# A change to a kernel

A Trainium2 kernel in raw Bass. Each change is traced through the code before it is run; then its result is given, and at the end why.

## The inputs

From the reference program:

~~~python
D_MODEL = 1024
BATCH = 1
SEQ = 512
DEPTH = 1
NSA_HEADS = 8
NSA_KV_HEADS = 2
NSA_HEAD_DIM = 64
NSA_GROUP = NSA_HEADS // NSA_KV_HEADS
NSA_WIDTH = NSA_HEADS * NSA_HEAD_DIM
CMP_BLOCK = 32
CMP_STRIDE = 16
SLC_BLOCK = 64
SLC_TOPK = 16
WINDOW = 512
Q_BLOCK = 128
FORCE_SCORE = 1e4
NEG_INF = -1e30
RWKV_HEADS = 8
RWKV_HEAD_DIM = 64
RWKV_WIDTH = RWKV_HEADS * RWKV_HEAD_DIM
DECAY_RANK = 64
ICLR_RANK = 64
VRES_RANK = 32
GATE_RANK = 128
LNX_EPS = 1e-5 * RWKV_HEAD_DIM
D_FF = 2816
CONV_WIDTH = 3
EPS = 1e-6
NSA_Q_COLS = NSA_WIDTH
NSA_KV_COLS = NSA_KV_HEADS * NSA_HEAD_DIM
NSA_GATE_COLS = NSA_HEADS * 3
RWKV_SPLITS = (RWKV_WIDTH, RWKV_WIDTH, RWKV_WIDTH, DECAY_RANK, ICLR_RANK, GATE_RANK)
RWKV_COLS = sum(RWKV_SPLITS)
MERGE_COLS = 2 * D_MODEL
IN_SPLITS = (NSA_Q_COLS, NSA_KV_COLS, NSA_KV_COLS, NSA_KV_COLS, NSA_KV_COLS, NSA_KV_COLS, NSA_KV_COLS, NSA_GATE_COLS, RWKV_COLS, MERGE_COLS)
IN_COLS = sum(IN_SPLITS)
DEPTH_2 = 2
N_MIXERS = 4
N_MOD = 9
def setup_inputs(seed=0):
    out = dict(first_inputs(seed))
    for name, value in second_inputs(seed + 1).items():
        if name != "x":
            out[name + "_2"] = value
    return out
def setup_inputs(seed=0):
    import zlib
    import numpy as np
    out = dict(_drawn_inputs(seed))
    spreads = {}
    factors = {'qk_gain': 5.349,
     'cmp_pe': 4.624,
     'rwkv_k_k': 5.445,
     'rwkv_ln_b': 8.0,
     'diff_lambda_2': 3.183,
     'diff_subln_g_2': 3.251}
    for name, (base, spread) in spreads.items():
        noise = np.random.default_rng([zlib.crc32(name.encode()), seed]).standard_normal(out[name].shape)
        drawn = base * np.exp(spread * noise) if base else spread * noise
        out[name] = __import__('jax').numpy.asarray(drawn.astype(out[name].dtype))
    for name, factor in factors.items():
        out[name] = (out[name] * factor).astype(out[name].dtype)
    return out
~~~

## The kernel

This version passes the check below. Parts that the changes do not touch are left out, as marked.

~~~python
from contextlib import ExitStack
import numpy as np
import concourse.bass as bass
from concourse import mybir
F32 = mybir.dt.float32
F32R = mybir.dt.float32r
I32 = mybir.dt.int32
ALU = mybir.AluOpType
ACT = mybir.ActivationFunctionType
AX = mybir.AxisListType
P = 128
S = 512
TT = S // P
D = 1024
KD = D // P
# ... lines 16 to 41 left out
for _name, _n in [("norm_mix", 8), ("norm_ffn", 8), ("final_g", 8), ("pool_scale", 8), ("subln", 1),
# ... lines 43 to 49 left out
for _name, _n in [("ident", 128), ("means", 128), ("pair", 128)]:
# ... lines 51 to 59 left out
RW_ACT_HEAD = ["kkq", "kstd", "sw", "a", "Ep", "En", "Em", "D", "g", "tokA", "tokV", "tokB", "tokK"]
RW_ACT_REST = ["+sw", "+a", "+kkq", "X0a", "X0b", "X1a", "T1a", "X1b", "T1b", "+kstd", "X2a", "T2a", "X2b", "T2b",
               "+Ep", "+En", "X3a", "T3a", "X3b", "T3b", "+Em", "+D", "X4a", "T4a", "X4b", "T4b", "+g", "T5a", "T5b",
# ... lines 63 to 118 left out
    return segments
def build(nc, A, out, first_block=True, second_block=True):
    seg = plan_stream(first_block, second_block)
    units = [(s, n) for s in seg.values() for n in range(len(s.shapes))]
    with ExitStack() as ctx:
        def sb(name, shape, dt=F32, on=ctx):
            return on.enter_context(nc.sbuf_tensor(name, shape, dt))
        def sem(name):
            return ctx.enter_context(nc.semaphore(name))
        cst = sb("cst", [P, NCST])
        vec = sb("vec", [P, NVEC])
# ... lines 130 to 135 stand in the diff
        w_hi = sb("w_hi", [P, 2, SLOT], F32R)
        w_lo = sb("w_lo", [P, 2, SLOT], F32R)
        norm_t = sb("norm_t", [P, 2, S])
        std = sb("std", [P, TT])
        warm_out = sb("warm_out", [P, 1])
        rstd = sb("rstd", [P, TT])
        rexp = sb("rexp", [P, 2, TT, P])
        if second_block:
            modv = sb("modv", [P, 2, 72])
            c_act = sb("c_act", [P, D])
            mod_w = sb("mod_w", [P, 2, D])
            mod_four = sb("mod_four", [P, 4])
            scales = sb("scales", [P, 2, 3, KD])
            gates = sb("gates", [P, 2, 3, KD])
            lam_in = sb("lam_in", [P, 4 * HD])
            lam_sum = sb("lam_sum", [P, 2])
            lam_exp = sb("lam_exp", [P, 2])
            neg_lam = sb("neg_lam", [P, 1])
            sub_gain = sb("sub_gain", [P, 1])
            nmax = sb("nmax", [P, 2, 2])
            coef = sb("coef", [P, 2, 8])
            ostd = sb("ostd", [P, DIFF_HEADS * TT])
            orstd = sb("orstd", [P, DIFF_HEADS * TT])
        ident, means = cst[:, 0:128], cst[:, 128:256]
        pair_ones = cst[:, 256:384]
        def v(name, n=0, count=1):
            return vec[:, VEC[name][0] + n:VEC[name][0] + n + count]
        psum = ctx.enter_context(nc.psum_tensor("psum", [P, 8, S], F32))
# ... lines 164 to 176 left out
        std_done = sem("std_done")
        warmed = sem("warmed")
        rstd_done = sem("rstd_done")
        rbc_done = sem("rbc_done")
        t_done = sem("t_done")
# ... lines 182 to 212 left out
        o_done = sem("o_done")
        osq_done = sem("osq_done")
        ossq_done = sem("ossq_done")
        ostd_done = sem("ostd_done")
        orstd_done = sem("orstd_done")
        obc_done = sem("obc_done")
        ovar_step = sem("ovar_step")
        ovar_done = sem("ovar_done")
        olo_pool = sem("olo_pool")
        qkhi_done = sem("qkhi_done")
        qklo_done = sem("qklo_done")
# ... lines 224 to 230 stand in the diff
            rw_pe, rw_act, rw_dve, rw_pool = sem("rw_pe"), sem("rw_act"), sem("rw_dve"), sem("rw_pool")
            nscore_done, nmask_done, nmax_done, nexp_done = sem("nscore_done"), sem("nmask_done"), sem("nmax_done"), sem("nexp_done")
            nscale_step, nturned, npt_done, npv_done, no_done = (sem("nscale_step"), sem("nturned"), sem("npt_done"),
                                                                 sem("npv_done"), sem("no_done"))
            zraw_done, zdiff_done, zm_done, zact_done, zset = (sem("zraw_done"), sem("zdiff_done"), sem("zm_done"),
                                                              sem("zact_done"), sem("zset"))
            vc_zero, rw_zero = sem("vc_zero"), sem("rw_zero")
            osplit_hi, osplit_lo = sem("osplit_hi"), sem("osplit_lo")
            sig_done, y_step, yhi_done, ylo_done = sem("sig_done"), sem("y_step"), sem("yhi_done"), sem("ylo_done")
        turned = sem("turned")
        out_copied = sem("out_copied")
        stored = sem("stored")
        def phase(*tensors):
            with ExitStack() as own:
                return [sb(n, shape, dt, own) for n, shape, dt in tensors]
        if first_block:
            mixer = ExitStack()
            o_nsa = sb("o_nsa", [P, 4, S], F32, mixer)
            def mixer_phase(*tensors):
                with ExitStack() as own:
                    return [sb(n, shape, dt, own) for n, shape, dt in tensors]
# ... lines 252 to 274 left out
            zm = sb("zm", [P, 14, S], F32, mixer)
# ... lines 276 to 302 left out
        x_tok, = phase(("x_tok", [P, TT, D], F32))
        _, hid_hi, hid_lo, s_buf, hid, taps = phase(
            ("apart_ffn", [P, APART], F32), ("hid_hi", [P, KF, S], F32R), ("hid_lo", [P, KF, S], F32R),
            ("s_buf", [P, 2, S], F32), ("hid", [P, 2, S], F32), ("taps", [P, 2, S], F32))
        z_tok, band = phase(("z_tok", [P, TT, D], F32), ("band", [P, 3, 4, P + 16], F32))
        qk_hi, qk_lo, v_tok, PT, es, ovar, raw_v = phase(
            ("qk_hi", [P, 2 * KD, S], F32R), ("qk_lo", [P, 2 * KD, S], F32R), ("v_tok", [P, TT, D], F32),
            ("PT", [P, 2, TT, S], F32), ("es", [P, DIFF_HEADS * TT, 2], F32), ("ovar", [P, DIFF_HEADS * TT], F32),
            ("raw_v", [P, 2, S], F32))
        rope, raw, turned_raw = PT[:, 0, 0:2], PT[:, 1, 0:2], PT[:, 1, 2:4]
        k_hi, q_hi, k_lo, q_lo = qk_hi[:, 0:KD], qk_hi[:, KD:], qk_lo[:, 0:KD], qk_lo[:, KD:]
        spare = c_act[:].rearrange("p (a s) -> p a s", a=2)
# ... lines 315 to 321 stand in the diff
            elif count > 1:
                with eng.Fori(start, start + count) as i:
                    body(i)
        def fixed(c, i):
            return (c + 4 * i, 0) if isinstance(i, int) else (c, i)
        def shape_of(c):
            s, n = units[c]
            return s.shapes[n]
        def slot(buf, c, kt, cols, ring):
            return buf[:, c % ring, 0:kt * cols].rearrange("p (k n) -> p k n", k=kt)
        def bank(c):
            return psum[:, c % 4, :]
# ... lines 334 to 341 left out
        NORM = {n: n - (0 if first_block else 2) for n in range(9)}
        POOLED = [1, 2, 3, 4, 5, 6, 7, 8]
        ADDS = KD - 2
        def sums_before(n_norm):
            return sum(1 if n in POOLED else KD for n in range(1, n_norm))
# ... lines 347 to 349 left out
        def adds_before(n_norm):
            return ADDS * POOLED.index(n_norm)
        ffns = ([0] if first_block else []) + ([1, 2, 3, 4] if second_block else [])
        last_norm = 8
        if not second_block:
            NORM[8] = 2
# ... lines 356 to 373 left out
        def _(sp):
            sp.dma_start(cst[:], A["cst"]).then_inc(cst_in, 16)
            for t in range(TT):
                sp.dma_start(x_tok[:, t], A["x"][t * P:(t + 1) * P, :]).then_inc(x_in[t], 16)
            sp.dma_start(vec[:], A["vec"]).then_inc(tables, 16)
            def load(c, i=0):
                c, i = fixed(c, i)
                kt, cols = shape_of(c)
                if not (isinstance(i, int) and c < NSTAGE):
                    sp.wait_ge(lo_done, c + 4 * i - NSTAGE + 1)
                sp.dma_start(stage[:, c % NSTAGE, 0:kt * cols], source(c, i)).then_inc(loaded[c % NSTAGE], 16)
            for s in seg.values():
                if s.name == "mix_in":
                    for n in range(NSTAGE):
                        load(s.first + n)
                    if second_block:
                        sp.dma_start(c_act[:], A["c"].to_broadcast([P, D])).then_inc(cond_in, 16)
                        sp.dma_start(lam_in[:], A["lam"].to_broadcast([P, 4 * HD])).then_inc(cond_in, 16)
                    for dst, src in ((w1_c, "cmp_w1"), (w2_c[:], "cmp_w2"), (cpe[:], "cmp_pe"), (tri[:], "tri"),
                                     (cadd[:], "cadd"), (cmul[:], "cmul")):
                        if dst is w1_c:
                            sp.wait_ge(turned, TT)
                            sp.wait_ge(sq_done, KD)
                        sp.dma_start(dst, A[src]).then_inc(ns_in, 16)
                    for n in range(NSTAGE, 17):
                        load(s.first + n)
                    sp.wait_ge(ns_pe, upto(NS_PE, "vw"))
                    for dst, src in ((low_up[:], "low_up"), (g_up[:], "g_up"), (rmask, "rmask"),
                                     (mask_in, "masks")):
                        sp.dma_start(dst, A[src]).then_inc(rw_in, 16)
                    for n in range(17, 27):
                        load(s.first + n)
                elif s.name.startswith("up"):
                    repeat(sp, 0, KF // 2, lambda i: [load(s.first + j, i) for j in range(4)])
                else:
                    for n in range(2 if s.name == "merge" else 0, len(s.shapes)):
                        if n == NSTAGE and s.name == "qkv":
                            sp.wait_ge(unit_done, s.first)
                            sp.dma_start(rope, A["rope"]).then_inc(tables, 16)
                        if s.name == "merge" and n == 2:
                            sp.wait_ge(rw_dve, upto(RW_DVE, ("o", PAIRS - 1)))
                        load(s.first + n)
                    if s.name == "pool":
# ... lines 417 to 423 stand in the diff
        @block.gpsimd
        def _(pool):
            pool.memset(eps[:, 0:1], EPS)
            pool.memset(eps[:, 1:2], LNX_EPS).then_inc(filled, 1)
            pool.memset(zero[:], 0.0).then_inc(filled, 1)
            def mod_load(t, slot):
                if not (isinstance(t, int) and t < 2):
                    pool.wait_ge(mod_done, t - 1)
                pool.dma_start(mod_w[:, slot], A["mod_w"][bass.ds(t, 1)].rearrange(
                    "a p n -> (a p) n")).then_inc(mod_in[slot], 16)
            def mod_loads(start, end):
# ... lines 435 to 440 left out
            def gather(n_norm, k):
                if 1 <= k <= ADDS:
                    at = adds_before(n_norm) + k
                    pool.wait_ge(sq_done, KD * NORM[n_norm] + k + 1)
# ... lines 445 to 448 left out
            def low_parts(n_norm):
                for k in range(1, KD, 2):
                    pool.wait_ge(hhi_done, KD * NORM[n_norm] + k + 1)
# ... lines 452 to 459 left out
            for p in range(PAIRS):
# ... lines 461 to 477 left out
                pool.wait_ge(rw_act, upto(RW_ACT, ("D", p)))
# ... lines 479 to 527 left out
        def _(act):
            def hi(c, i=0):
# ... lines 530 to 536 left out
                act.activation(w_hi[:, c % 2, 0:kt * cols], stage[:, c % NSTAGE, 0:kt * cols],
                               ACT.Copy).then_inc(hi_done, 1)
            def square(n_norm, k):
                at = KD * NORM[n_norm] + k
                act.wait_ge(x_ready, at + 1)
                if k >= 2 and n_norm in POOLED:
# ... lines 543 to 545 left out
                act.activation(sq(n_norm, k), xT[:, k], ACT.Square).then_inc(sq_done, 1)
# ... lines 547 to 552 left out
            def root(n_norm):
                if n_norm == 0:
                    act.wait_ge(sq_done, KD)
                    act.activation(std[:], ostd[:, 0:TT], ACT.Sqrt, bias=eps[:, 0:1], scale=1.0 / D).then_inc(std_done, 1)
                    return
                act.wait_ge(ssq_done, sums_before(n_norm + 1))
                act.activation(std[:], psum[:, 4, 0:TT], ACT.Sqrt, bias=eps[:, 0:1]).then_inc(std_done, 1)
# ... lines 560 to 562 left out
            def round_h(n_norm, shift, also={}):
                for k in range(KD):
                    for c in also.get(k, ()):
                        hi(c)
                    at = KD * NORM[n_norm] + k
                    act.wait_ge(t_done, at + 1)
                    if k % 2 and n_norm > 1:
# ... lines 570 to 572 left out
                        act.activation(h_hi[:, k], turn_t[k % 4], ACT.Copy).then_inc(hhi_done, 1)
                    else:
                        act.activation(h_hi[:, k], turn_t[k % 4], ACT.Identity, bias=shift(k)).then_inc(hhi_done, 1)
            def up(f):
                s, pairs = seg[f"up{f}"], PAIR[f]
                def body(i):
                    for q in range(2):
# ... lines 580 to 586 left out
                            act.activation(s_buf[:, q], bank(s.tile + 2 * q), ACT.Silu).then_inc(silu_done, 1)
                        hi(s.first + 2 * q + 3, i)
                        act.wait_ge(hid_done, p + 1)
                        act.activation(hid_hi[:, bass.ds(2 * i + q, 1), :].rearrange("p a n -> p (a n)"), hid[:, q],
                                       ACT.Copy).then_inc(hidhi_done, 1)
                for start, count in UP_RUNS[f]:
                    repeat(act, start, count, body)
            def down(f, n_norm):
                s = seg[f"down{f}"]
                for n in range(KD):
                    if n == 1:
                        warm(ACT.Sqrt)
# ... lines 599 to 604 stand in the diff
                    if n == 0:
                        warm(ACT.Sqrt)
                    hi(s.first + n + 2)
                    square(n_norm, n)
            act.wait_ge(filled, 2)
            warm(ACT.Sqrt)
            for t in range(TT):
                act.wait_ge(x_in[t], 16)
                if t >= 2:
                    act.wait_ge(sq_done, 2 * t - 2)
                junk = (norm_t[:] if t % 2 else rexp[:].rearrange("p a t n -> p a (t n)")).rearrange("p a n -> p (a n)")
# ... lines 616 to 618 left out
            if first_block:
# ... lines 620 to 642 left out
                def compressed(c):
                    after_ns(ns_pe, NS_PE, f"c{c}")
                    ns(f"cb{c}", act.activation(cb[:, c:c + 1], psum[:, 4 + c, NC:NC + 1], ACT.Copy))
                    act.wait_ge(ns_act, upto(NS_ACT, f"cb{c}"))
                    ns(f"h{c}", act.activation(hid_c[:, c, 0:NC], psum[:, 4 + c, 0:NC], ACT.Silu, bias=cb[:, c:c + 1]))
                def doubled(kind):
                    for g in range(NSA_GROUPS):
                        for half in range(2):
                            src = k_n[HD * g:HD * g + HD, kind]
                            ns(f"kd{4 * kind + 2 * g + half}",
                               act.activation(kd[HD * half:HD * half + HD, kind, g], src, ACT.Copy))
# ... lines 654 to 667 left out
                ns("stdk", act.activation(stat_n[:, 4:6].rearrange("p a t c -> p (a t c)"), psum[:, 6, 0:16], ACT.Sqrt,
                                          bias=eps[:, 0:1], scale=1.0 / HD))
# ... lines 670 to 675 left out
                ns("kcstd", act.activation(stat_n[0:NC, 6, 0, :], psum[0:NC, 4, 0:2], ACT.Sqrt, bias=eps[0:NC, 0:1],
                                           scale=1.0 / HD))
# ... lines 678 to 682 left out
                ns("stdq", act.activation(stat_n[:, 0:4].rearrange("p a t c -> p (a t c)"), psum[:, 7, 0:32], ACT.Sqrt,
                                          bias=eps[:, 0:1], scale=1.0 / HD))
# ... lines 685 to 687 left out
                for g in range(NSA_GROUPS):
                    for half in range(2):
                        ns(f"kcd{2 * g + half}", act.activation(kcd[HD * half:HD * half + HD, g, 0:NC],
                                                                kc_n[HD * g:HD * g + HD, 0:NC], ACT.Copy))
# ... lines 692 to 695 left out
                ns("gt", act.activation(gate_t[:], psum[:, 6, 0:TT * 24].rearrange("p (t n) -> p t n", t=TT), ACT.Copy))
# ... lines 697 to 699 left out
                for n, name in enumerate(("vs", "vw")):
                    after_ns(ns_pe, NS_PE, name)
                    ns(name, act.activation(v_nt[:, n], psum[:, 6 + n, :].rearrange("p (t n) -> p t n", t=TT), ACT.Copy))
                def take_z(n, src):
# ... lines 704 to 706 left out
                    act.activation(zraw[:, n % 2, 1:S + 1], src, ACT.Copy).then_inc(zraw_done, 1)
# ... lines 708 to 730 left out
                def head(p, *names):
# ... lines 732 to 734 left out
                    for name in names:
# ... lines 736 to 741 left out
                        if name == "g":
                            given(p, "g")
                            rw(p, "g", act.activation(keeps[odd], psum[:, 0, :], ACT.Copy))
# ... lines 745 to 750 left out
                        if name == "Ep":
                            done(p, "relm")
                            rw(p, "Ep", act.activation(ARs[odd][:, :, 1, :], Kt[:].rearrange("p (t n) -> p t n", t=TT),
                                                       ACT.Exp, scale=-DECAY))
                        if name == "En":
                            act.wait_ge(rw_act, upto(RW_ACT, ("Ep", p)))
                            rw(p, "En", act.activation(Kt[:], Kt[:], ACT.Exp, scale=DECAY))
                        if name == "Em":
                            rw(p, "Em", act.activation(tDs[odd], tDs[odd], ACT.Exp, scale=-DECAY))
                        if name == "D":
                            rw(p, "D", act.activation(Dc[:, odd, 0:NCH - 1], Dc[:, odd, 0:NCH - 1], ACT.Exp, scale=-DECAY))
                        if name[0:3] == "tok":
                            given(p, name)
                            n, b = {"A": (0, 6), "B": (1, 7), "K": (2, 0), "V": (3, 2)}[name[3]]
                            rw(p, name, act.activation(tok[:, n], psum[:, b, :].rearrange("p (c n) -> p c n", c=NCH),
                                                       ACT.Copy))
                M = 4 * NSA_HEADS
                for m in range(M + 2):
                    if m == 2:
                        for half in range(2):
                            after_ns(ns_pe, NS_PE, f"ct{half}")
                            ns(f"ct{half}", act.activation(PTc[:, half], psum[:, 4 + half, :], ACT.Copy))
                    if m >= 2:
# ... lines 774 to 777 left out
                        for e in range(2):
                            act.activation(pt_block(G, e, j),
                                           psum[:, 4 + e, 0:(j + 1) * P].rearrange("p (t n) -> p t n", n=P),
                                           ACT.Copy).then_inc(npt_done, 1)
# ... lines 782 to 801 left out
                head(0, "Ep", "En", "Em", "D", "g")
                hi(s.first + 26)
                head(0, "tokA", "tokV", "tokB", "tokK")
                AHEAD = {1: ("kstd",), 2: ("Ep", "En"), 3: ("Em", "D"), 4: ("g",), 5: ()}
                for p in range(PAIRS):
                    head(p + 1, "sw", "a", "kkq")
                    def taken(name, dst, b, n):
                        given(p, ("Y" if name[0] == "T" else "X") + name[1:])
                        rw(p, name, act.activation(heads(dst[:, 4 * n:4 * n + 4]), psum[:, b + n, 0:4 * HD], ACT.Copy))
# ... lines 811 to 819 left out
                    rw(p, "MV", act.activation(MV, psum[:, 0, :], ACT.Copy))
                    given(p, "U0")
                    rw(p, "U0", act.activation(U0[:].rearrange("p c d -> p (c d)"), psum[:, 1, :],
                                               ACT.Copy))
                    given(p, "AT")
                    rw(p, "AT", act.activation(AT[:, 1:NCH - 1], psum[:, 4, :].rearrange(
                        "p (c n) -> p c n", c=NCH)[:, 1:NCH - 1], ACT.Copy))
                    given(p, "u")
                    rw(p, "U", act.activation(Ut[:].rearrange("p c d -> p (c d)"), psum[:, 1, :], ACT.Copy))
                    given(p, "y")
                    act.wait_ge(rw_pool, upto(RW_POOL, ("K", min(p + 1, PAIRS - 1))))
                    rw(p, "y", act.activation(tA[:], psum[:, 7, :], ACT.Copy))
# ... lines 832 to 835 left out
                    rw(p, "vstd", act.activation(kst[:].rearrange("p t c -> p (t c)"), psum[:, 1, 0:8], ACT.Sqrt,
                                                 bias=eps[:, 1:2], scale=1.0 / HD))
                    head(p + 1, "tokK")
                act.wait_ge(rw_dve, upto(RW_DVE, ("o", PAIRS - 1)))
                for k in range(KD):
                    act.activation(o_hi[:, k], o_nsa[:, k] if k < 4 else zm[:, k - 4], ACT.Copy).then_inc(osplit_hi, 1)
                s = seg["merge"]
                for n in range(KD):
# ... lines 844 to 851 left out
                    act.activation(y_hi[:, n], y_t, ACT.Copy).then_inc(yhi_done, 1)
# ... lines 853 to 857 left out
            if second_block:
# ... lines 859 to 871 left out
                for half in range(2):
                    act.wait_ge(unit_done, s.first + 2 * half + 2)
                    for tt in (0, 2):
                        act.activation(z_tok[:, tt, half * S:half * S + S], psum[:, z_bank(half, tt), :],
                                       ACT.Copy).then_inc(z_act, 1)
# ... lines 877 to 892 left out
                def qk_round(m):
                    act.wait_ge(roped, 3 * (m + 1))
                    act.activation(qk_hi[:, m], norm_t[:, m % 2], ACT.Copy).then_inc(qkhi_done, 1)
                def take_v(h):
                    act.wait_ge(post_done, h + 1)
                    act.activation(v_tok[:, :, h * P:(h + 1) * P],
                                   psum[:, 4, :].rearrange("p (t n) -> p t n", t=TT), ACT.Copy).then_inc(vtok_done, 1)
# ... lines 900 to 909 left out
                def root_o(n):
                    first, last = ROOTS[n]
                    act.wait_ge(ovar_done, last)
                    act.activation(ostd[:, TT * first:TT * last], ovar[:, TT * first:TT * last], ACT.Sqrt,
                                   scale=float(D // P)).then_inc(ostd_done, 1)
                def round_o(h):
                    act.wait_ge(ot_done, h + 1)
                    act.activation(h_hi[:, h], turn_t[h % 4], ACT.Copy).then_inc(ohi_done, 1)
                for m in range(4 * DIFF_HEADS + 3):
                    if m >= 3:
# ... lines 920 to 926 left out
                        act.activation(PT[:, h % 2, :, j * P:(j + 1) * P],
                                       psum[:, 4, :].rearrange("p (t n) -> p t n", t=TT),
                                       ACT.Copy).then_inc(pt_done, 1)
# ... lines 930 to 937 left out
                    if m < 4 * DIFF_HEADS and m % 4 == 0:
                        take_v(m // 4)
                        hi(s.first + 18 + m // 4)
                    if m in SQUARE_AT:
                        square_o(SQUARE_AT[m])
                for step, h in (("sq", 6), ("root", 0), ("sq", 7), ("hi", 0), ("hi", 1), ("root", 1), ("hi", 2), ("hi", 3),
                                ("hi", 4), ("hi", 5), ("hi", 6), ("hi", 7)):
                    {"sq": square_o, "hi": round_o, "root": root_o}[step](h)
                mixed_out("attn_out", 7)
                root(7)
                round_h(7, shift(1, 2))
# ... lines 949 to 958 stand in the diff
                c, i = fixed(c, i)
                if c >= NU:
                    return
                kt, cols = shape_of(c)
                dve.wait_ge(hi_done, c + 4 * i + 1)
                dve.tensor_tensor(w_lo[:, c % 2, 0:kt * cols], stage[:, c % NSTAGE, 0:kt * cols],
                                  w_hi[:, c % 2, 0:kt * cols].bitcast(F32), ALU.subtract).then_inc(lo_done, 1)
            def spread(n_norm):
                dve.wait_ge(std_done, NORM[n_norm] + 1)
                dve.reciprocal(rstd[:], std[:]).then_inc(rstd_done, 1)
                if NORM[n_norm] == 0:
                    lo(0)
                    dve.wait_ge(x_ready, KD)
                dve.wait_ge(rbc_done, NORM[n_norm] + 1)
            def norm(n_norm, scale, shift, also={}):
                base = KD * NORM[n_norm]
                spread(n_norm)
                for k in range(KD + 1):
                    if NORM[n_norm] == 0 and k == 2:
                        lo(1)
                    if k < KD:
# ... lines 980 to 983 left out
                        dve.scalar_tensor_tensor(out=turn_t[k % 4], in0=xT[:, k], scalar=scale(k),
                                                 in1=psum[:, 5, :], op0=ALU.mult, op1=ALU.mult).then_inc(t_done, 1)
                    if k % 2:
                        dve.wait_ge(hhi_done, base + k)
# ... lines 988 to 990 left out
            def mod(t, i=0):
# ... lines 992 to 998 left out
                dve.tensor_tensor_reduce(out=mod_w[:, t % 2], in0=mod_w[:, t % 2], in1=c_act[:], scale=1.0, scalar=0.0,
# ... lines 1000 to 1016 left out
            def up(f):
                s, pairs = seg[f"up{f}"], PAIR[f]
                def tap(half, c, i):
                    u = c - s.first
                    col = vec[:, bass.ds(VEC["conv"][0] + 3 * (u + 4 * i), 3)]
                    base = 3 * (u + 4 * i)
# ... lines 1023 to 1025 left out
                    dve.wait_ge(tap_done, base + 1)
                    dve.scalar_tensor_tensor(out=taps[:, half, 1:S], in0=src[:, 0:S - 1], scalar=col[:, 1:2],
                                             in1=taps[:, half, 1:S], op0=ALU.mult, op1=ALU.add).then_inc(tap_done, 1)
                    dve.wait_ge(tap_done, base + 2)
# ... lines 1030 to 1060 left out
            def add_to_x(s, n, last_unit, gate):
                dve.wait_ge(unit_done, last_unit + 1)
                dve.scalar_tensor_tensor(out=xT[:, n], in0=bank(s.tile + n), scalar=gate(n), in1=xT[:, n],
# ... lines 1064 to 1088 left out
            for tt in range(TT):
                dve.wait_ge(turned, tt + 1)
                dve.tensor_copy(xT[:, :, tt * P:(tt + 1) * P], psum[:, 2 * tt:2 * tt + 2, :].rearrange(
# ... lines 1092 to 1094 left out
            if first_block:
# ... lines 1096 to 1107 left out
                def own(name):
# ... lines 1109 to 1121 left out
                def rec(name, first, last):
                    done(f"std{name}")
                    ns(f"rec{name}", dve.reciprocal(rec_n[:, first:last].rearrange("p a t c -> p (a t c)"),
                                                    stat_n[:, first:last].rearrange("p a t c -> p (a t c)")))
                    own(f"rec{name}")
# ... lines 1127 to 1156 left out
                def less_c(half):
                    pc = half_c(half)
                    own(f"add{2 * half + 1}")
                    ns(f"max{half}", dve.tensor_reduce(cmx[:], pc, AX.X, ALU.max))
                    own(f"max{half}")
                    ns(f"sub{half}", dve.tensor_tensor(pc, pc, along(cmx[:]), ALU.subtract))
                def share_c(half):
                    pc = half_c(half)
                    done(f"ce{half}")
                    if half:
                        own("p0")
                    ns(f"sum{half}", dve.tensor_reduce(csum[:], pc, AX.X, ALU.add))
                    own(f"sum{half}")
                    ns(f"rec{half}", dve.reciprocal(csum[:], csum[:]))
                    own(f"rec{half}")
# ... lines 1172 to 1176 left out
                    own(f"mask{half}")
# ... lines 1178 to 1185 left out
                if second_block:
                    dve.wait_ge(c_done, 1)
                    for n in range(2):
                        a = lam_in[:, 2 * n * HD:(2 * n + 1) * HD]
                        dve.tensor_tensor_reduce(out=a, in0=a, in1=lam_in[:, (2 * n + 1) * HD:(2 * n + 2) * HD],
                                                 scale=1.0, scalar=0.0, op0=ALU.mult, op1=ALU.add,
# ... lines 1192 to 1231 left out
                ns("kcrec", dve.reciprocal(rec_n[0:NC, 6, 0], stat_n[0:NC, 6, 0]))
                own("kcrec")
# ... lines 1234 to 1292 left out
                def own(p, name):
# ... lines 1294 to 1300 left out
                def head(p, *names):
# ... lines 1302 to 1306 left out
                    def step(name, ins):
                        rw(p, name, ins)
                        own(p, name)
                    for name in names:
                        if name == "kk0":
                            if p >= 2:
                                own(p - 2, "o")
# ... lines 1314 to 1330 left out
                        if name == "krec":
                            step("krec", dve.reciprocal(krec[:], kst[:]))
# ... lines 1333 to 1366 left out
                for m in range(M + 1):
# ... lines 1368 to 1380 left out
                    if 1 <= m <= M:
# ... lines 1382 to 1385 left out
                        dve.reciprocal(coef_n[:, b], esum_n[:, b]).then_inc(nscale_step, 1)
# ... lines 1387 to 1427 left out
                for p in range(PAIRS):
                    def step(name, ins, wait=True):
                        rw(p, name, ins)
                        if wait:
                            own(p, name)
                    own(p, "P1b")
# ... lines 1434 to 1460 left out
                    step("vrec", dve.reciprocal(krec[:], kst[:]))
# ... lines 1462 to 1497 left out
            if second_block:
# ... lines 1499 to 1505 left out
                def scale(layer, which):
# ... lines 1507 to 1512 left out
                norm(2, scale(0, 0), shift(0, 0))
# ... lines 1514 to 1516 left out
                norm(3, scale(0, 1), shift(0, 1), {7: (s.first + 2,)})
# ... lines 1518 to 1523 left out
                for n in range(KD):
                    dve.wait_ge(pool_y, n + 1)
                    dve.scalar_tensor_tensor(out=xT[:, n], in0=bank(s.tile + n), scalar=gate(0, 1)(n), in1=xT[:, n],
                                             op0=ALU.mult, op1=ALU.add).then_inc(x_ready, 1)
                norm(4, scale(0, 2), shift(0, 2))
# ... lines 1529 to 1533 left out
                norm(5, scale(1, 0), shift(1, 0))
                up(3)
                down(3, gate(1, 0))
                norm(6, scale(1, 1), shift(1, 1))
# ... lines 1538 to 1575 left out
                def var_o(h):
                    cols = slice(TT * h, TT * h + TT)
                    dve.wait_ge(exp_done, 2 * TT * (h + 1))
                    dve.scalar_tensor_tensor(out=ovar[:, cols], in0=es[:, cols, 0], scalar=EPS * P / D, in1=es[:, cols, 0],
# ... lines 1580 to 1583 left out
                def rec_o(n):
                    cols = slice(TT * ROOTS[n][0], TT * ROOTS[n][1])
                    dve.wait_ge(ostd_done, n + 1)
                    dve.reciprocal(orstd[:, cols], ostd[:, cols]).then_inc(orstd_done, 1)
# ... lines 1588 to 1599 left out
                for m in range(M + 1):
# ... lines 1601 to 1610 left out
                    if 1 <= m <= M:
# ... lines 1612 to 1614 left out
                        dve.reciprocal(coef[:, b, 1:2], es[:, g, 1:2]).then_inc(comb_step, 1)
# ... lines 1616 to 1625 left out
                    if m % 4 == 1:
                        lo(s.first + 18 + m // 4)
                    if m >= 11 and (m - 11) % 4 == 0:
                        take_o((m - 11) // 4)
                    if m in VAR_AT:
                        var_o(VAR_AT[m])
                for step, h in (("var", 5), ("take", 6), ("rec", 0), ("take", 7), ("norm", 0), ("var", 6), ("norm", 1), ("low", 0),
                                ("var", 7), ("norm", 2), ("rec", 1), ("norm", 3), ("low", 2), ("norm", 4), ("low", 4),
                                ("norm", 5), ("norm", 6), ("low", 6), ("norm", 7)):
                    {"take": take_o, "rec": rec_o, "norm": norm_o, "var": var_o, "low": low_o}[step](h)
                mixed_out("attn_out", gate(1, 1))
# ... lines 1637 to 1649 stand in the diff
                c, i = fixed(c, i)
                kt, cols = shape_of(c)
                pe.wait_ge(lo_done, c + 4 * i + 1)
                wh, wl = slot(w_hi, c, kt, cols, 2), slot(w_lo, c, kt, cols, 2)
                a_hi, a_lo = acts
                dst = bank(tile)[0:cols, :]
                for n, k in enumerate(k_tiles):
                    pe.matmul(dst, wh[:, n], a_hi[:, k], start=start and n == 0, stop=False)
                    pe.matmul(dst, wh[:, n], a_lo[:, k], start=False, stop=False)
                    m = pe.matmul(dst, wl[:, n], a_hi[:, k], start=False, stop=stop and n == kt - 1)
                m.then_inc(unit_done, 1)
            def keep_busy(count):
                for cols in count:
                    for at in range(0, cols, 256):
                        pe.matmul(psum[:, 7, at:at + 256], ident, cst[:, 0:256], start=True, stop=True)
            def sum_squares(n_norm, k):
                def over_tokens(src, start, stop):
                    for tt in range(TT):
                        m = pe.matmul(psum[:, 4, tt:tt + 1], src[:, tt * P:(tt + 1) * P], means[:, 0:1],
                                      start=start and tt == 0, stop=stop, skip_group_check=True)
                    return m
                first = k == 0
                if n_norm in POOLED:
                    if k < KD - 1:
                        return
# ... lines 1675 to 1685 stand in the diff
                    m = pe.matmul(psum[:, 5, tt * P:(tt + 1) * P], rstd[:, tt:tt + 1].to_broadcast([P, P]), ident,
                                  start=True, stop=True)
                m.then_inc(rbc_done, 1)
                if n_norm in POOLED:
                    keep_busy([512, 512])
            def up(f, n_norm):
                s, pairs = seg[f"up{f}"], PAIR[f]
                def body(i):
                    for j in range(4):
                        if not (isinstance(i, int) and i == 0):
                            pe.wait_ge(hid_done, pairs + 2 * i - 1 + j // 2)
# ... lines 1697 to 1703 left out
            def first_units(s, n_norm):
                kt, cols = shape_of(s.first)
                for k in range(KD + LAG):
                    for e, at in ((0, k), (1, k - LAG)):
# ... lines 1708 to 1712 left out
                        if e == 0:
                            pe.wait_ge(hhi_done, KD * NORM[n_norm] + k + 1)
# ... lines 1715 to 1722 left out
            def down(f, n_norm):
                s, pairs = seg[f"down{f}"], PAIR[f]
                for n in range(KD):
                    if n < 4:
                        pe.wait_ge(hid_done, pairs + KF - 1 + n // 2)
                    else:
                        pe.wait_ge(x_ready, KD * NORM[n_norm] + n - 3)
# ... lines 1730 to 1735 left out
            def mixed_out(name, n_norm, operands):
                s = seg[name]
                for n in range(KD):
                    if n >= 4:
                        pe.wait_ge(x_ready, KD * NORM[n_norm] + n - 3)
# ... lines 1741 to 1745 left out
            for tt in range(TT):
                pe.wait_ge(x_in[tt], 16)
                for k in range(KD):
                    m = pe.transpose(psum[:, 2 * tt + k // 4, k % 4 * P:(k % 4 + 1) * P], x_tok[:, tt, k * P:(k + 1) * P], ident)
                m.then_inc(turned, 1)
            if first_block:
                spread_rstd(0)
# ... lines 1753 to 1762 left out
                def turn(dst, src, rows=P):
                    for t in range(TT):
                        last = pe.transpose(dst[:, t], src[:, t * P:(t + 1) * P], ident[0:rows, 0:rows])
# ... lines 1766 to 1784 left out
                def over_rows(n, b):
                    made(f"rexp{n}")
                    for t in range(TT):
                        last = pe.transpose(psum[:, b, t * P:(t + 1) * P], rexp_n[:, n % 2, t], ident)
# ... lines 1789 to 1830 left out
                ns("kcrs", pe.transpose(psum[:, 5, 0:NC], rexp_n[0:NC, 0, 0], ident[0:NC, 0:NC]))
# ... lines 1832 to 1907 left out
                def head(p, *names):
# ... lines 1909 to 1911 left out
                    for name in names:
# ... lines 1913 to 1932 left out
                        if name == "krs":
# ... lines 1934 to 1936 left out
                            for t in range(TT):
                                last = pe.transpose(psum[:, 0 if p else 3, t * P:(t + 1) * P], rexp_k[:, t], ident)
# ... lines 1939 to 1942 left out
                        if name[0:3] == "tok":
# ... lines 1944 to 1955 left out
                            for c in range(NCH):
                                for hd in heads:
                                    part = src[hd, c // 2, chunk(c % 2)] if name == "tokA" else src[hd, chunk(c)]
                                    by = DD[hd, c] if name in ("tokB", "tokK") and c < NCH - 1 else ident[hd, hd]
# ... lines 1960 to 1975 left out
                for m in range(M + 2):
# ... lines 1977 to 1991 left out
                    if m >= 2:
# ... lines 1993 to 1999 left out
                        for e in range(2):
                            for kt in range(j + 1):
                                last = pe.transpose(psum[:, 4 + e, kt * P:(kt + 1) * P],
                                                    Pn[:, g % 2, e, kt * P:(kt + 1) * P], ident)
# ... lines 2004 to 2006 left out
                    if m == 1:
                        pe.wait_ge(ns_dve, upto(NS_DVE, "p1"))
                        for half in range(2):
                            for t in range(TT):
                                last = pe.transpose(psum[:, 4 + half, t * P:(t + 1) * P],
                                                    Pc[:, t, 4 * half:4 * half + 4].rearrange("p h n -> p (h n)"), ident)
# ... lines 2013 to 2039 left out
                for p in range(PAIRS):
# ... lines 2041 to 2048 left out
                    for n in range(2):
                        rw(p, "X0" + "ab"[n], each(n, 6 + n, lambda dst, hd, c: pe.matmul(
                            dst, XT[hd, c], ident[hd, hd], start=c % 4 == 0, stop=c % 4 == 3, skip_group_check=True)))
                    made(p, "P2a")
                    for n in range(2):
                        for hd in heads:
                            last = pe.matmul(psum[hd, 4 + n, 0:4 * HD], ident[hd, hd],
# ... lines 2056 to 2092 left out
                    for c in range(1, NCH - 1):
                        for hd in heads:
                            pe.matmul(psum[hd, 4, chunk(c)], ident[hd, hd], DD[hd, c], start=c == 1, stop=False,
# ... lines 2096 to 2146 left out
                    for t in range(TT):
                        last = pe.transpose(psum[:, 1, t * P:(t + 1) * P], MV[:, t * P:(t + 1) * P], ident)
# ... lines 2149 to 2175 left out
                spread_rstd(1)
                up(0, 1)
                down(0, 2 if second_block else 8)
            if second_block:
                spread_rstd(2)
                up(1, 2)
                down(1, 3)
                spread_rstd(3)
                s = seg["pool"]
                for g in range(4):
                    c = s.first + g
                    pe.wait_ge(lo_done, c + 1)
                    pe.wait_ge(hhi_done, KD * NORM[3] + 2 * g + 2)
# ... lines 2189 to 2191 left out
                    for tt in range(TT):
                        if g == 2 and tt == 2:
                            pe.wait_ge(t_done, KD * NORM[3] + KD)
# ... lines 2195 to 2215 left out
                spread_rstd(4)
                up(2, 4)
                down(2, 5)
                spread_rstd(5)
                up(3, 5)
                down(3, 6)
                spread_rstd(6)
# ... lines 2223 to 2236 left out
                def turn_v(h, turned_p):
# ... lines 2238 to 2240 left out
                    for tt in range(TT):
                        last = pe.transpose(psum[:, 4, tt * P:(tt + 1) * P], raw_v[:, h % 2, tt * P:(tt + 1) * P], ident)
# ... lines 2243 to 2280 left out
                def spread_o(h):
# ... lines 2282 to 2284 left out
                    for tt in range(TT):
                        at = TT * h + tt
                        last = pe.matmul(psum[:, 3 * (h % 2), tt * P:(tt + 1) * P],
                                         orstd[:, at:at + 1].to_broadcast([P, P]), ident, start=True, stop=True)
# ... lines 2289 to 2307 left out
                for m in range(M + 3):
# ... lines 2309 to 2312 left out
                    if m >= 3:
# ... lines 2314 to 2318 left out
                        for kt in range(TT):
                            last = pe.transpose(psum[:, 4, kt * P:(kt + 1) * P],
                                                E[g % 3][:, 0, kt * P:(kt + 1) * P], ident)
# ... lines 2322 to 2328 left out
                    if m < M and m % 4 == 0:
                        turn_v(m // 4, max(m - 2, 0))
                for kt in range(TT):
                    weigh(DIFF_HEADS - 1, kt)
                for step, h in (("sum", 6), ("spread", 0), ("spread", 1), ("sum", 7), ("out", 0), ("spread", 2), ("out", 1),
                                ("spread", 3), ("out", 2), ("spread", 4), ("out", 3), ("spread", 5), ("out", 4),
                                ("spread", 6), ("out", 5), ("spread", 7), ("out", 6), ("out", 7)):
                    {"sum": sum_o, "spread": spread_o, "out": first_out}[step](h)
                def out_unit(n):
                    if n >= 2:
                        product(seg["attn_out"].first + n, 0, range(KD), (h_hi, h_lo), seg["attn_out"].tile + n, True, True)
                mixed_out("attn_out", 7, out_unit)
# ... lines 2341 to 2355 stand in the diff
def columns(x):
    return np.ascontiguousarray(np.asarray(x).reshape(-1, P).T)
def constants():
    eye = np.eye(P, dtype=np.float32)
    pair = np.kron(np.eye(2, dtype=np.float32), np.ones((HD, HD), np.float32))
    rot = HD // 4
    half = rot // 2
    cst = np.concatenate([eye, np.full((P, P), 1.0 / D, np.float32), pair], axis=1)
    inv = (1.0 / (np.float32(500000.0) ** (np.arange(0, rot, 2, dtype=np.float32) / np.float32(rot)))).astype(np.float32)
    ang = (np.arange(S, dtype=np.float32)[:, None] * inv[None, :]).astype(np.float32)
    rope = np.zeros((P, 2, S), np.float32)
    rope[:, 0] = 1.0
# ... lines 2368 to 2374 left out
    for kind, tt in enumerate((0, 1, TT - 1)):
# ... lines 2376 to 2382 left out
def arrays_of(inputs):
# ... lines 2384 to 2386 left out
    parts = {"norm_mix": columns(x["norm_mix"][0]), "norm_ffn": columns(x["norm_ffn"][0]),
             "final_g": columns(x["final_g_2"]), "pool_scale": columns(x["pool_scale_2"]),
# ... lines 2389 to 2409 left out
    a["mod_w"] = x["mod_w_2"].transpose(0, 2, 1).reshape(2 * MOD_TILES, P, D)
# ... lines 2411 to 2440 left out
def kernel(**inputs):
# ... lines 2442 to 2447 left out
    out = nc.dram_tensor("out", (S, D), F32, kind="ExternalOutput").ap()
    build(nc, A, out)
    r = run_bass_kernel_spmd(nc, [{f"in_{n}": a for n, a in arrays.items()}], core_ids=[0])
    return r.results[0]["out"].reshape(1, S, D)
~~~

## The check

Each version is built for the chip and then run in the instruction-level simulator with its race detector on. The run must end, and the outputs must be finite and agree with the reference within bounds. A version can fail by a data race, a semaphore race, a deadlock, NaN or inf, wrong values, a read of memory that it has not written, or a refusal by the build. The simulator fills memory that was never written with NaN and refuses most reads of bytes that still belong to an earlier tile.

## Change 1, to the kernel above

~~~diff
--- before.py
+++ after.py
@@ -130,6 +130,8 @@
         eps = sb("eps", [P, 2])
         zero = sb("zero", [P, 1])
         xT = sb("xT", [P, KD, S])
+        with ExitStack() as own:
+            y_out = sb("y_out", [P, KD, S], F32, own)
         h_hi = sb("h_hi", [P, KD, S], F32R)
         h_lo = sb("h_lo", [P, KD, S], F32R)
         stage = sb("stage", [P, NSTAGE, SLOT])
@@ -224,7 +226,7 @@
         ot_done = sem("ot_done")
         ohi_done = sem("ohi_done")
         olo_done = sem("olo_done")
-        xt_done = sem("xt_done")
+        xt_done, y_done, out_half = sem("xt_done"), sem("y_done"), sem("out_half")
         if first_block:
             ns_in, ns2_in, rw_in = sem("ns_in"), sem("ns2_in"), sem("rw_in")
             ns_pe, ns_act, ns_dve = sem("ns_pe"), sem("ns_act"), sem("ns_dve")
@@ -315,7 +317,9 @@
         E = [mod_w[:, n].rearrange("p (c s) -> p c s", c=2) for n in range(2)] + [spare]
         o_sq = [norm_t[:, h % 2] for h in range(6)] + [spare[:, 0], spare[:, 1]]
         o_raw = [v_tok[:, :, h * P:(h + 1) * P] for h in range(DIFF_HEADS)]
-        y_out, out_tok = phase(("y_out", [P, 2, S], F32), ("out_tok", [P, TT, D], F32))
+        out_tok, = phase(("out_tok", [P, TT, D], F32),)
+        def out_bank(half, tt):
+            return (1, 2, 3, 4)[tt] if half else (5, 6, 7, 0)[tt]
         def repeat(eng, start, count, body):
             if count == 1:
                 body(start)
@@ -417,7 +421,8 @@
                         sp.wait_ge(unit_done, s.first)
                         sp.dma_start(band[:], A["band"]).then_inc(tables, 16)
             for tt in range(2):
-                sp.wait_ge(out_copied, 8)
+                sp.wait_ge(out_copied, 2 * tt + 2)
+                sp.wait_ge(out_half, 2 * tt + 2)
                 sp.dma_start(out.rearrange("(t p) d -> p t d", p=P)[:, 2 * tt:2 * tt + 2, :],
                              out_tok[:, 2 * tt:2 * tt + 2, :]).then_inc(stored, 16)
             sp.wait_ge(stored, 32)
@@ -599,6 +604,8 @@
                     for j in range(3):
                         hi(s.first + 3 * n + j + 2)
                     square(n_norm, n)
+                    if n_norm == last_norm:
+                        act.activation(y_out[:, n], xT[:, n], ACT.Copy, scale=v("final_g", n)).then_inc(y_done, 1)
             def mixed_out(name, n_norm, tiles=range(KD)):
                 s = seg[name]
                 for n in tiles:
@@ -949,10 +956,11 @@
                 up(4)
                 down(4, 8)
             root(last_norm)
-            for k in range(KD):
-                act.wait_ge(xt_done, k + 1)
-                act.activation(out_tok[:, :, k * P:(k + 1) * P],
-                               psum[:, k % 4, :].rearrange("p (t n) -> p t n", t=TT), ACT.Copy).then_inc(out_copied, 1)
+            act.wait_ge(rstd_done, NORM[last_norm] + 1)
+            for tt in range(TT):
+                act.wait_ge(xt_done, 1 if tt < 2 else 2 * tt)
+                act.activation(out_tok[:, tt, 0:S], psum[:, out_bank(0, tt), :], ACT.Copy,
+                               scale=rstd[:, tt:tt + 1]).then_inc(out_copied, 1)
         @block.vector
         def _(dve):
             def lo(c, i=0):
@@ -1637,13 +1645,13 @@
                 norm(7, scale(1, 2), shift(1, 2))
                 up(4)
                 down(4, gate(1, 2))
-            n_norm = last_norm
-            spread(n_norm)
-            for k in range(KD):
-                if k >= 2:
-                    dve.wait_ge(xt_done, k - 1)
-                dve.scalar_tensor_tensor(out=y_out[:, k % 2], in0=xT[:, k], scalar=v("final_g", k),
-                                         in1=psum[:, 5, :], op0=ALU.mult, op1=ALU.mult).then_inc(t_done, 1)
+            dve.wait_ge(std_done, NORM[last_norm] + 1)
+            dve.reciprocal(rstd[:], std[:]).then_inc(rstd_done, 1)
+            dve.wait_ge(rstd_done, NORM[last_norm] + 1)
+            for tt in range(TT):
+                dve.wait_ge(xt_done, (2, 3, 5, 7)[tt])
+                dve.tensor_scalar(out_tok[:, tt, S:D], psum[:, out_bank(1, tt), :], rstd[:, tt:tt + 1], None,
+                                  ALU.mult).then_inc(out_half, 1)
         @block.tensor
         def _(pe):
             def product(c, i, k_tiles, acts, tile, start, stop):
@@ -1675,11 +1683,24 @@
                     first = False
                     pe.wait_ge(acc_done, adds_before(n_norm) + ADDS)
                     over_tokens(sq_sum, True, False)
-                    keep_busy([512])
+                    if n_norm == last_norm:
+                        turn_out(0, 0)
+                        turn_out(0, 1)
+                    else:
+                        keep_busy([512])
                 pe.wait_ge(sq_done, KD * NORM[n_norm] + k + 1)
                 over_tokens(sq(n_norm, k), first, k == KD - 1).then_inc(ssq_done, 1)
-                if n_norm in POOLED:
+                if n_norm in POOLED and n_norm != last_norm:
                     keep_busy([256])
+            def turn_out(half, tt):
+                pe.wait_ge(y_done, KD // 2 * (half + 1))
+                if out_bank(half, tt) == 4:
+                    pe.wait_ge(std_done, NORM[last_norm] + 1)
+                for k in range(KD // 2):
+                    m = pe.transpose(psum[:, out_bank(half, tt), k * P:(k + 1) * P],
+                                     y_out[:, KD // 2 * half + k, tt * P:(tt + 1) * P], ident)
+                if half or tt:
+                    m.then_inc(xt_done, 1)
             def spread_rstd(n_norm):
                 pe.wait_ge(rstd_done, NORM[n_norm] + 1)
                 for tt in range(TT):
@@ -2341,15 +2362,11 @@
                 spread_rstd(7)
                 up(4, 7)
                 down(4, 8)
-            spread_rstd(last_norm)
-            base = KD * NORM[last_norm]
-            for k in range(KD):
-                pe.wait_ge(t_done, base + k + 1)
-                if k >= 4:
-                    pe.wait_ge(out_copied, k - 3)
-                for tt in range(TT):
-                    m = pe.transpose(psum[:, k % 4, tt * P:(tt + 1) * P], y_out[:, k % 2, tt * P:(tt + 1) * P], ident)
-                m.then_inc(xt_done, 1)
+            turn_out(1, 0)
+            turn_out(1, 1)
+            for tt in range(2, TT):
+                turn_out(0, tt)
+                turn_out(1, tt)
 def units_of(w, kt):
     k, n = w.shape
     return np.ascontiguousarray(w.reshape(kt, P, n // P, P).transpose(2, 1, 0, 3)).reshape(n // P, P, kt * P)
~~~

### Trace

1. The hunks in order.
- Allocation: `y_out` [P, 8, 512] F32 (16 KiB per partition) is opened on a private stack that closes before `h_hi` is allocated.
- Semaphores: `y_done` and `out_half` are new; `xt_done` is recounted.
- Phase: the old `y_out` leaves, `out_tok` stands alone, and `out_bank` gives half 0 banks 5, 6, 7, 0 and half 1 banks 1, 2, 3, 4.
- SP: each store waits on `out_copied` and `out_half`.
- ACT `down`: at the last norm a scaled copy of `xT[:, n]` goes into `y_out[:, n]`.
- ACT tail: it waits `rstd_done`, then four scaled copies of half 0.
- DVE tail: reciprocal, then four `tensor_scalar` of half 1.
- PE `sum_squares`: two `turn_out` calls replace a `keep_busy`; the trailing `keep_busy([256])` is skipped at the last norm; `turn_out` is defined.
- PE tail: six more `turn_out` calls replace `spread_rstd` and the old turns.

2. Allocation. `sb("y_out", [P, KD, S], F32, own)` matches `sb(name, shape, dt, on)`. The stack closes, so `h_hi` [P, 8, 512] F32R, also 16 KiB, takes the same bytes, the idiom `phase` uses. Permanent space does not grow. Does a `y_out` write overtake a read of `h_hi`? The last users of `h_hi` are the products of `up(4, 7)` and the low-part subtractions for norm 7. `y_out[:, n]` follows `square(8, n)`, which waits `act.wait_ge(x_ready, at + 1)`. `x_ready` comes from `add_to_x`, which waits `unit_done` of a down unit. PE matmuls complete in program order, as the Trainium skill's TensorE page states, so every up product is finished by then. The subtractions fed `h_lo`, which those products consumed. PE's `down` works from the hidden buffers. The alias is ordered.

3. New ACT instruction: `act.activation(y_out[:, n], xT[:, n], ACT.Copy, scale=v("final_g", n))`. Is the operand legal? Input and output are SBUF F32 and scale is a [P, 1] pointer. The Trainium skill's ScalarE page says scale may be an immediate or a per-partition pointer, and that copy appears in every table set, so the preceding `warm(ACT.Sqrt)` does no harm. The skill's page on ScalarE activation tables names Copy among functions with special operand handling, without forbidding a pointer scale; a small doubt stays there. `final_g` was loaded with `vec` by the `tables` DMA. `x_ready` comes from DVE, whose taps already used `vec`, so the load is ordered. `xT[:, n]` has no later writer.

4. `down(4, 8)` on PE. `sum_squares(8, k)` returns for k below 7. At k = 7 it waits `acc_done`, issues the `sq_sum` columns into bank 4, then `turn_out(0, 0)` and `turn_out(0, 1)`, then waits `sq_done` and closes the bank 4 sum. Do the transposes disturb the open sum? They write banks 5 and 6; the skill's PSUM page confines flag clearing to the written bank. Can `pe.wait_ge(y_done, 4)` block for ever? `y_done` 4 needs ACT at n = 3, hence `x_ready` for tile 3 and PE's product for tile 3. The preceding `acc_done` wait already needs squares past that point. The exact call place in `down` is left out, but the sum at k = 7 needs tile 7's product before it anyway. No cycle appears.

5. Bank reuse. Bank 5 was last read by DVE in `norm(7)`; its last `t_done` led to the last `hhi_done`, which PE awaited in `up(4)`. Bank 6 has no user in the printed norm and FFN lines; the earlier attention readers stand behind norm 7. Banks 1, 2, 3 and 0 held down tiles. The first write to any of them is `turn_out(1, 0)`, which waits `y_done` 8, thus all eight `x_ready`, thus every `add_to_x` read is complete. Bank 0 comes later, in `turn_out(0, 3)`: its own wait is only 4, but it sits behind `turn_out(1, 0)` in PE's order. Bank 7 held only PE's `keep_busy`. Bank 4 is read by `root(8)`; `if out_bank(half, tt) == 4` waits `std_done` at NORM + 1, which that root increments. All eight banks are distinct, so no reader shares a bank with a PE write.

6. `xt_done` by hand. Order: (0,0) none, (0,1) 1, (1,0) 2, (1,1) 3, (0,2) 4, (1,2) 5, (0,3) 6, (1,3) 7. ACT waits `1 if tt < 2 else 2 * tt`: 1, 1, 4, 6. Count 1 covers (0,0) because PE completes in order. DVE waits 2, 3, 5, 7. Each number is exactly its own tile's increment, and only PE increments this semaphore in the printed lines.

7. Tail cycle check. PE's last turn waits `std_done`; ACT's root waits `ssq_done`, already issued by PE in `sum_squares`. ACT then waits `rstd_done`, from DVE, which waits only `std_done` first. `rstd` is overwritten after PE's `spread_rstd(7)` read it, long finished. DVE waits on its own `rstd_done` before using `rstd` as a scalar, which meets the stale-scalar warning of the skill's VectorE page. The dropped last increments of `rbc_done` and `t_done` lose their waits in the same hunks; other waits shown concern earlier norms. That leaves no one stranded.

8. Values. `over_tokens` puts token tile tt in column tt with tokens on partitions, so `rstd[:, tt:tt + 1]` is per token. `turn_out` puts feature block 4·half + k at columns k·128. First trip: half 0, tt 0, k 0 to 3 fills features 0 to 511 for tokens 0 to 127. Last: half 1, tt 3, k 3 is `y_out[:, 7, 384:512]` into bank 4, columns 384 to 511. ACT writes `out_tok[:, tt, 0:512]`, DVE `512:1024`. The result is x·g·rstd, as before.

9. DVE operand check: `tensor_scalar(out_tok[:, tt, S:D], psum[...], rstd[:, tt:tt + 1], None, ALU.mult)` has one PSUM tensor, an SBUF pointer scalar and an F32 SBUF output. Shapes are [128, 512] on both sides. The PE transposes are F32 in, F32 out, with the F32 `ident`, like those of `x_tok`.

10. `out_tok` moves to the phase base, over older phase tensors. Are there late readers of those bytes? ACT writes after `rstd_done`, behind all eight down tiles and Pool's `acc_done`, so PE's reads of the hidden buffers and Pool's work are past. DVE writes behind `std_done`, with the same chain. The phase is not larger than before.

11. SP: store 0 waits 2 and 2, so tiles 0 and 1 of both halves; store 1 waits 4 and 4. ACT and DVE are FIFO and increment one per tile, from one engine each. `stored` reaches 32 as awaited.

12. Weighing: no fault stands. The riskiest new access is the write of `y_out` over `h_hi`, closed by `act.wait_ge(x_ready, at + 1)`; next is bank 4, closed by the `std_done` wait. The residue is the Copy pointer scale and unseen lines. The forecast is that the version should pass.

Verdict before the run: it passes the check (chance of passing: 91 in 100).

### Result

The version passed the check.

## Why change 1 passed

A near version failed with a data race:

~~~text
PsumBankConflict: PSUM bank conflict (core 0): DVE READ(psum) and the earlier PE WRITE(psum) both use PSUM bank 4, partitions 0-31, and nothing orders them: the earlier instruction is PE instruction #13497 and engine DVE is only synchronized with PE instructions through #13493.
Prior Instruction I-18451 :  PE Matmult out=[dt.float32@psum_set+2432:[[4096, 128], [1, 128]]] in=[dt.float32@cst_set:[[384, 128], [1, 128]], dt.float32@y_out_set+3968:[[4096, 128], [1, 128]]] start_tensor_calc=True stop_tensor_calc=True is_transpose=True tile_size=(128, 128) tile_position=(0, 0)  update:S[xt_done]++1
[cut]
~~~

From that version to this one:

~~~diff
--- before.py
+++ after.py
@@ -1650,5 +1650,5 @@
             dve.wait_ge(rstd_done, NORM[last_norm] + 1)
             for tt in range(TT):
-                dve.wait_ge(xt_done, (2, 3, 5, 6)[tt])
+                dve.wait_ge(xt_done, (2, 3, 5, 7)[tt])
                 dve.tensor_scalar(out_tok[:, tt, S:D], psum[:, out_bank(1, tt), :], rstd[:, tt:tt + 1], None,
                                   ALU.mult).then_inc(out_half, 1)
~~~

The easiest place to break is the last DVE copy, which reads bank 4 just after PE fills it. PE turns in the order (0,0), (0,1), (1,0), (1,1), (0,2), (1,2), (0,3), (1,3). With `if half or tt:` only the first gives no increment, so the rest bring `xt_done` to 1 through 7. DVE reads half 1, whose turns end at 2, 3, 5 and 7, exactly `(2, 3, 5, 7)[tt]`. `out_bank(1, 3)` is 4.

The near version waited for 6, which marks the end of (0,3) in bank 0. Its message shows this: DVE was synchronized through PE #13493, while the conflicting write is #13497, four transposes later, and each `turn_out` issues four. `psum_set+2432` is 4·512 + 384, the last block of bank 4; `y_out_set+3968` is 7·512 + 384, the last feature tile at the last token tile. Waiting for 7 covers that write.

The deciding rule, from the message and the PSUM skill page, is that PE and DVE accesses to one bank and quadrant must be ordered. The earlier reader of bank 4, the root, is covered by the wait on `std_done` in `turn_out`.

The trace in hindsight. The forecast was right. Step 6 decided it: its recount gives 2, 3, 5, 7 for DVE and 1, 1, 4, 6 for ACT, and the near run confirms that 7 is needed.

Step 5 has two false phrases. "Bank 7 held only PE's `keep_busy`": ACT also reads it, in `stdq` and in the copy of `psum[:, 7, :]` into `tA`, both earlier in the first block. "no reader shares a bank with a PE write": DVE reads banks 1 to 4, which PE writes, and only the waits order them.

Step 4 leaned on the left-out call place in `down`; step 5 on left-out users of bank 6. The pass settles, for the simulator, step 3's doubt about Copy with a pointer scale. On the chip that is not run.

To carry over. When a change has one engine fill PSUM banks in a mixed order and another read some of them by a shared count, list each increment in issue order and check that every reader's wait is no lower than the count at the end of its own bank's fill.
